# A change to a kernel

A Trainium2 kernel in Tile. Each change is traced through the code before it is run; then its result is given, and at the end why.

## The inputs

From the reference program:

~~~python
D_MODEL = 1024
BATCH = 1
SEQ = 512
DEPTH = 1
N_META = 16
SSM_WIDTH = D_MODEL // 2
SSM_GROUP = 16
SSM_GROUPS = SSM_WIDTH // SSM_GROUP
SSM_STATE = 64
MLSTM_WIDTH = D_MODEL // 2
MLSTM_HEADS = 4
MLSTM_HEAD_DIM = MLSTM_WIDTH // MLSTM_HEADS
MLSTM_CHUNK = 64
QK_CONV = 4
FFN_DIM = 2816
FFN_CONV = 3
NORM_EPS = 1e-6
PAD_LOG_INPUT_GATE = -1e4
IN_WIDTHS = (SSM_WIDTH, MLSTM_WIDTH, MLSTM_WIDTH, MLSTM_WIDTH, MLSTM_WIDTH, MLSTM_HEADS, MLSTM_HEADS, D_MODEL, D_MODEL)
IN_SPLITS = tuple(int(s) for s in np.cumsum(IN_WIDTHS)[:-1])
N_IN = int(sum(IN_WIDTHS))
HEAD_DIM = 64
N_HEADS = D_MODEL // HEAD_DIM
N_MOBA = N_HEADS // 4
N_FOX = (N_HEADS - N_MOBA) // 2
N_DIL = N_HEADS - N_MOBA - N_FOX
N_ALIBI = N_MOBA + N_DIL
MOBA_BLOCK = 256
MOBA_TOPK = 3
MOBA_QCHUNK = 32
FOX_QBLOCK = 128
DIL_PAIRS = ((128, 1), (512, 4), (2048, 16))
DIL_BLOCK = 128
D_FF = 4 * D_MODEL
QKV_COLS = 3 * D_MODEL
FOX_GATE_COLS = N_FOX * HEAD_DIM
W_MOBA = N_MOBA * HEAD_DIM
EPS = 1e-6
def setup_inputs(seed=0):
    out = dict(first_inputs(seed))
    for name, value in second_inputs(seed + 1).items():
        if name != "x":
            out[name + "_2"] = value
    return out
def setup_inputs(seed=0):
    import zlib
    import numpy as np
    out = dict(_drawn_inputs(seed))
    spreads = {}
    factors = {'g_mix_post': 3.292,
     'ssm_lambda_re': 8.0,
     'b_qk_conv': 4.444,
     'g_head_norm': 3.896,
     'g_ffn_pre': 3.214,
     'g_ffn_post': 4.757,
     'b_ffn_conv': 4.746,
     'attn_norm_2': 5.109,
     'b_forget_2': 3.489,
     'q_gain_2': 8.0,
     'k_gain_2': 8.0,
     'out_gain_2': 6.346,
     'mlp_norm_2': 4.356}
    for name, (base, spread) in spreads.items():
        noise = np.random.default_rng([zlib.crc32(name.encode()), seed]).standard_normal(out[name].shape)
        drawn = base * np.exp(spread * noise) if base else spread * noise
        out[name] = __import__('jax').numpy.asarray(drawn.astype(out[name].dtype))
    for name, factor in factors.items():
        out[name] = (out[name] * factor).astype(out[name].dtype)
    return out
~~~

## The kernel

This version passes the check below. Parts that the changes do not touch are left out, as marked.

~~~python
import math
from contextlib import ExitStack
import numpy as np
import concourse.bass as bass
import concourse.tile as tile
from concourse import mybir
from concourse._compat import with_exitstack
F = mybir.dt.float32
R = mybir.dt.float32r
I32 = mybir.dt.int32
AF = mybir.ActivationFunctionType
OP = mybir.AluOpType
PSUM = bass.MemoryType.PSUM
D = 1024
L = 528
S = 512
HF = 258
EPS = 1e-6
NEG = -1e30
G, NP, GH, NCH = 32, 64, 16, 66
VEC = {}
_n = 0
# ... lines 23 to 30 left out
NVEC = _n
# ... lines 32 to 37 left out
    def cols(a):
        a = a.reshape(-1)
        return a.reshape(-1, 128).T
    vec = np.zeros((128, NVEC), f4)
    def put(name, a):
        b, e = VEC[name]
        vec[: a.shape[0], b : b + a.shape[1]] = a
# ... lines 45 to 67 left out
    def tiles(w):
        k, m = w.shape
        return w.reshape(k // 128, 128, m // 128, 128).transpose(2, 1, 0, 3).reshape(m // 128, 128, k)
# ... lines 71 to 88 left out
    def tok(w):
        return w.reshape(8, 128, 256).transpose(1, 0, 2).reshape(128, 2048)
# ... lines 91 to 107 left out
OUT_SHAPE = (8, 128, S)
class Core:
    def __init__(self, tc, ctx, I, O, dbg=False):
# ... lines 111 to 114 left out
        self.cp = ctx.enter_context(tc.tile_pool(name="const", bufs=1))
        self.wp = ctx.enter_context(tc.tile_pool(name="weights", bufs=2))
        self.xp = ctx.enter_context(tc.tile_pool(name="xn", bufs=1))
        self.sp = ctx.enter_context(tc.tile_pool(name="small", bufs=2))
        self.ones = self.cp.tile([128, 1], F, name="ones")
        nc.vector.memset(self.ones, 1.0)
        self.vec = self.cp.tile([128, NVEC], F, name="vec")
        nc.scalar.dma_start(self.vec, I["vec"])
        warm = self.cp.tile([128, 1], F, name="warm")
        nc.scalar.activation(warm, self.ones, AF.Square)
        self.idn = self.cp.tile([128, 128], F, name="idn")
# ... lines 126 to 128 left out
        self.m4 = self.cp.tile([128, 128], F, name="m4")
        self.mB = self.cp.tile([16, 128], F, name="mB")
# ... lines 131 to 134 left out
        self.xh = self.xp.tile([128, 8, L], R, name="xh")
        self.xl = self.xp.tile([128, 8, L], R, name="xl")
    def dump(self, name, hi, lo=None):
        if not self.dbg or "dbg_" + name not in self.O:
            return
        o = self.O["dbg_" + name]
        self.nc.sync.dma_start(o[0], hi.bitcast(F) if lo is not None else hi)
        if lo is not None:
            self.nc.sync.dma_start(o[1], lo.bitcast(F))
    def v(self, name, c=0, n=1, p=128):
        b = VEC[name][0]
        return self.vec[:p, b + c : b + c + n]
    def split_w(self, src, n, eng=None):
        nc = self.nc
        self.wi += 1
        wp = self.wpx if self.wpx is not None and self.wi % 2 else self.wp
        raw = self.wp.tile([128, 1024], F, name="wr", tag="wr", bufs=3)
        nc.sync.dma_start(raw[:, :n], src)
        hi = wp.tile([128, 1024], R, name="wh", tag="wh", bufs=2)
        nc.scalar.copy(hi[:, :n], raw[:, :n])
        lo = wp.tile([128, 1024], R, name="wl", tag="wl", bufs=2)
        (eng or nc.vector).tensor_sub(lo[:, :n], raw[:, :n], hi[:, :n].bitcast(F))
        return hi.rearrange("p (k m) -> p k m", m=128), lo.rearrange("p (k m) -> p k m", m=128)
    def mm3(self, outs, w, kt, xh, xl, first=True, last=True):
        hi, lo = w
        for k in range(kt):
            for t, (a, x) in enumerate(((hi, xh), (hi, xl), (lo, xh))):
                for p, o in enumerate(outs):
                    self.nc.tensor.matmul(o, a[:, k, :], x(k, p), start=first and k == 0 and t == 0,
                                          stop=last and k == kt - 1 and t == 2)
    def rsqrt(self, v, n, out=None):
        nc, sp = self.nc, self.sp
        i = sp.tile([128, n], I32, name="rs_i", tag=f"rs_i{n}")
        nc.vector.tensor_scalar(i, v.bitcast(I32), 1, None, op0=OP.logical_shift_right)
        nc.vector.tensor_scalar(i, i, -1, 0x5F3759DF, op0=OP.mult, op1=OP.add)
        h = sp.tile([128, n], F, name="rs_h", tag=f"rs_h{n}")
        nc.vector.tensor_scalar_mul(h, v, -0.5)
        y = i.bitcast(F)
        a = sp.tile([128, n], F, name="rs_a", tag=f"rs_a{n}")
        for it in range(3):
# ... lines 175 to 177 left out
            y2 = out if last and out is not None else sp.tile([128, n], F, name="rs_y", tag=f"rs_y{n}")
# ... lines 179 to 181 left out
    def tok_rstd(self, ps, acc, starts, scale=1.0 / D):
        nc, n = self.nc, len(starts)
        for i, a in enumerate(acc):
            self.tok_sum(ps, a, starts, i == 0, i == len(acc) - 1)
        return self.tok_finish(ps, n, scale)
    def tok_sum(self, ps, a, starts, first, last):
        for j, s in enumerate(starts):
            self.nc.tensor.matmul(ps[:, j : j + 1], a[:, s : s + 128], self.ones, start=first and j == 0,
                                  stop=last, skip_group_check=True)
    def tok_finish(self, ps, n, scale=1.0 / D):
        nc = self.nc
        v = self.sp.tile([128, n], F, name="ms", tag=f"ms{n}")
        nc.vector.tensor_scalar(v, ps[:, :n], scale, EPS, op0=OP.mult, op1=OP.add)
        return self.rsqrt(v, n)
    def bcast_cols(self, cols, placed):
        for j, o in placed:
            self.nc.tensor.transpose(o, cols[:, j : j + 1].to_broadcast([128, 128]), self.idn)
    def exp_small(self, x, n):
        nc, sp = self.nc, self.sp
        def t(nm, d=F):
            return sp.tile([128, n], d, name=nm, tag=f"{nm}{n}", bufs=1)
# ... lines 203 to 219 left out
HEADTOK = (14, 270)
def mixer(c):
    nc, tc, I = c.nc, c.tc, c.I
    V, A, P = nc.vector, nc.scalar, nc.gpsimd
    xh, xl = c.xh, c.xl
    with ExitStack() as ctx:
        mp = ctx.enter_context(tc.tile_pool(name="mix", bufs=1))
        pd, pm = c.pd, c.pm
        def dense_ps():
            return pd.tile([128, 2, 512], F, name="d", tag="d")
        def misc():
            return pm.tile([128, 512], F, name="m", tag="m")
        hp = ctx.enter_context(tc.tile_pool(name="heads", bufs=1))
        dr = ctx.enter_context(tc.tile_pool(name="restack", bufs=2, space=bass.MemoryType.DRAM))
        fctx = ctx.enter_context(ExitStack())
        fs = fctx.enter_context(tc.tile_pool(name="front", bufs=1))
        ssm = Ssm(c, hp, fs, misc, dr)
        with tc.tile_pool(name="xin", bufs=7, side="right") as xi:
            xts = []
            for k in range(8):
                xt = xi.tile([128, L], F, name="xt")
# ... lines 241 to 246 left out
            for k in range(8):
                sq = xi.tile([128, L], F, name="sq", tag="sq" if k % 4 else f"acc{k}", bufs=2 if k % 4 else 1)
# ... lines 249 to 254 left out
        rstd = mp.tile([128, L], F, name="rstd")
        rst2 = mp.tile([128, 2, HF], F, name="rst2")
# ... lines 257 to 264 left out
        def proj_full(idx, eng=None):
            w = c.split_w(I["w1"][idx], 1024, eng)
            ps = dense_ps()
            c.mm3([ps[:, 0, :264], ps[:, 1, :264]], w, 8,
                  lambda k, p: xh[:, k, 264 * p : 264 * p + 264], lambda k, p: xl[:, k, 264 * p : 264 * p + 264])
            return ps
        def proj_part(src, n=1024, a=None, b=None):
            w = c.split_w(src, n)
            ps = dense_ps()
            if a is None:
                fa = lambda k, p: xh[:, k, HEADTOK[p] : HEADTOK[p] + HF]
                fb = lambda k, p: xl[:, k, HEADTOK[p] : HEADTOK[p] + HF]
            else:
                fa, fb = (lambda k, p: a[:, k, p]), (lambda k, p: b[:, k, p])
            c.mm3([ps[:, 0, :HF], ps[:, 1, :HF]], w, n // 128, fa, fb)
            return ps
        fs2 = fctx.enter_context(tc.tile_pool(name="front2", bufs=1))
# ... lines 282 to 286 left out
        for m in range(4):
            ps = proj_full(m, P)
            u = fs2.tile([128, 8, NCH], F, name="u", tag="sa", bufs=2)
# ... lines 290 to 309 left out
        bp = bctx.enter_context(tc.tile_pool(name="yb", bufs=1))
        ybh = bp.tile([128, 4, 2, HF], R, name="ybh")
        ybl = bp.tile([128, 4, 2, HF], R, name="ybl")
        cctx = ctx.enter_context(ExitStack())
        ml.cp = cctx.enter_context(tc.tile_pool(name="core", bufs=1))
        ml.consts()
        yctx = ctx.enter_context(ExitStack())
        yp = yctx.enter_context(tc.tile_pool(name="ya", bufs=1, side="right"))
        ya = hp.tile([128, 2, 4, 2, HF], R, name="ya", tag="A17")
        yah, yal = ya[:, 0], ya[:, 1]
        mgh = hp.tile([128, 8, 2, HF], R, name="mgh", tag="B18")
        mgl = [None] * 8
        def glu():
# ... lines 323 to 329 left out
            for m in range(4):
                ps = proj_part(I["wglu"][m], 512, yah, yal)
                sg = yp.tile([128, 2, HF], F, name="sg", tag="sg", bufs=2)
# ... lines 333 to 342 left out
        def merge(m):
            sig = []
            for j in range(2):
                ps = proj_part(I["w1"][20 + 2 * m + j])
                sg = hp.tile([128, 2, HF], F, name=f"sg{j}", tag="sig", bufs=6)
# ... lines 348 to 356 left out
            mgl[m] = hp.tile([128, 2, HF], R, name="mgl", tag="qkv", bufs=8)
# ... lines 358 to 377 left out
        c.x1 = y = c.ctx.enter_context(tc.tile_pool(name="resid", bufs=1, side="right")).tile(
            [128, 8, 2, HF], F, name="x1")
        c.wpx = c.fctx.enter_context(tc.tile_pool(name="fweights", bufs=2, side="right"))
        op = ctx.enter_context(tc.tile_pool(name="merge", bufs=2))
# ... lines 382 to 391 left out
        for m in range(8):
            xr = op.tile([128, 2, HF], F, name="xr", tag="xr", bufs=4)
            for p in range(2):
                nc.sync.dma_start(xr[:, p], I["hT"][m][:, HEADTOK[p] : HEADTOK[p] + HF])
            t = op.tile([128, 2, HF], F, name="pt", tag="pt", bufs=2)
# ... lines 397 to 402 left out
        rr = c.xp.tile([128, 2, HF], F, name="ffn_rstd", tag="rrow")
# ... lines 404 to 411 left out
def weave(gens, side=None, extra=()):
    n = len(gens) - len(extra)
    live, once = list(gens[:n]), list(gens[n:])
    while live or once:
        for g in list(live):
            if next(g, live) is live:
                live.remove(g)
        if side is not None:
            next(side, None)
        if once:
            next(once.pop(0))
class SumSq:
    def __init__(self, c, pool, n, count):
        self.c, self.pool, self.n, self.count, self.k = c, pool, n, count, 0
        self.parts = []
    def add(self, y, a=1):
        c = self.c
        if self.k == 0:
            sq = self.pool.tile([128, self.n], F, name="nacc", tag="nacc", bufs=1)
        else:
            sq = self.pool.tile([128, self.n], F, name="nsq", tag="nsq", bufs=2)
        c.nc.scalar.activation(sq if a == 1 else sq.rearrange("p (a b) -> p a b", a=a), y, AF.Square)
        if self.k in (0, self.count - 1):
            self.parts.append(sq)
        else:
            c.nc.gpsimd.tensor_add(self.parts[0], self.parts[0], sq)
        self.k += 1
class PostNorm(SumSq):
    def __init__(self, c, pool, n, count=8):
        super().__init__(c, pool, n, count)
    def finish(self, ps, outs, scale=1.0 / D):
        c = self.c
        n = self.n
        starts = (0, 128, 256, 384) if n == 512 else (0, 128, 256, 384, 388)
        cols = c.tok_rstd(ps, self.parts, starts, scale)
        if n == 512:
            c.bcast_cols(cols, [(j, outs[0][:, 128 * j : 128 * j + 128]) for j in range(4)])
        else:
            c.bcast_cols(cols, [(0, outs[0][:, 0:128]), (1, outs[0][:, 128:256]), (2, outs[0][:, 256:384])])
            c.bcast_cols(cols, [(j, outs[1][:, s - 256 : s - 128]) for j, s in ((2, 256), (3, 384), (4, 388))])
        return cols
class PreNorm(SumSq):
    def __init__(self, c, pool, n, g):
        super().__init__(c, pool, n, 8)
        self.g = g
    def split(self, k, x):
        c, n = self.c, self.n
        nc = c.nc
        h, l = (t[:, k, :n].rearrange("p (a b) -> p a b", a=2) for t in (c.xh, c.xl))
        nc.scalar.activation(h, x, AF.Copy, scale=c.v(self.g, k))
        nc.vector.scalar_tensor_tensor(l, x, c.v(self.g, k), h.bitcast(F), op0=OP.mult, op1=OP.subtract)
        self.add(x, 2)
    def finish(self, ps, starts):
        return self.c.tok_rstd(ps, self.parts, starts)
class Ssm:
    def __init__(self, c, pool, front, misc, dram):
        self.c, self.ss, self.misc, self.dr = c, front, misc, dram
        self.hp = pool
        ss = front
        self.rb = ss.tile([128, 2, G, GH], F, name="ssm_b", tag="t4", bufs=2)
        self.rc = ss.tile([128, 2, G, GH], F, name="ssm_c")
        self.CA = pool.tile([128, G, 9, GH], F, name="CA", tag="B18")
        self.X = pool.tile([128, NCH, 2, G], F, name="X", tag="A17")
        self.Yi = pool.tile([128, G, NCH], F, name="Yi")
        self.AR = pool.tile([128, 2, G], F, name="AR")
        self.AI = pool.tile([128, 2, G], F, name="AI")
        self.U, self.ws = {}, {}
    def pads(self):
        ss, dram = self.ss, self.dr
        z = ss.tile([GH, 896], F, name="z", tag="t4", bufs=2)
        self.c.nc.vector.memset(z, 0.0)
        self.kd = []
        for i in range(2):
            kd = dram.tile([GH, 1920], F, name="kd", tag=f"kd{i}", bufs=1)
            self.c.nc.scalar.dma_start(kd[:, :896], z)
            self.kd.append(kd)
    def load(self):
        nc, I = self.c.nc, self.c.I
        nc.sync.dma_start(self.rb.rearrange("p a g h -> p a (g h)"), I["ssm"][:, 0:2])
        nc.sync.dma_start(self.rc.rearrange("p a g h -> p a (g h)"), I["ssm"][:, 2:4])
    def t32(self, nm, n=G, dt=F):
        return self.ss.tile([128, n], dt, name=nm, tag=f"sm{n}", bufs=13)
    def coeffs(self):
        c, nc, ss = self.c, self.c.nc, self.ss
        V, A = nc.vector, nc.scalar
# ... lines 497 to 520 left out
        pr = ss.tile([128, 9, G], F, name="pr")
        pi = ss.tile([128, 9, G], F, name="pi")
# ... lines 523 to 526 left out
        for lo, n in ((1, 1), (2, 2), (4, 4)):
# ... lines 528 to 531 left out
            m1 = ss.tile([128, 4, G], F, name="m1", tag="cm", bufs=2)
# ... lines 533 to 535 left out
            m2 = ss.tile([128, 4, G], F, name="m2", tag="cm", bufs=2)
# ... lines 537 to 556 left out
        self.BB1 = ss.tile([128, G, GH], F, name="BB1")
        self.BB2 = ss.tile([128, G, GH], F, name="BB2")
        m3 = ss.tile([128, G, GH], F, name="m3", tag="m34")
        def bc(x):
            return x.unsqueeze(2).to_broadcast([128, G, GH])
# ... lines 562 to 564 left out
        m4 = ss.tile([128, G, GH], F, name="m4", tag="m34")
# ... lines 566 to 570 left out
        self.pis = ss.tile([128, 9, G], F, name="pis")
# ... lines 572 to 576 left out
    def powers(self):
        V = self.c.nc.vector
        t = self.fs2.tile([128, 2, 9, G], F, name="cpow", tag="ws", bufs=2)
        self.prs, self.pin = t[:, 0], t[:, 1]
        for o, x, a in ((self.prs, self.pr, self.c.v("sgn")), (self.pin, self.pi, -1.0)):
            V.tensor_scalar_mul(o.rearrange("p e g -> p (e g)"), x.rearrange("p e g -> p (e g)"), a)
    def table(self, eng, out, tmp, x1, x2, p1, p2, gs, e0, ne):
        n = 8
        shp = [128, n, ne, GH]
        def xb(x):
            return x[:, gs : gs + n].unsqueeze(2).to_broadcast(shp)
        def pb(p):
            return p[:, e0 : e0 + ne, gs : gs + n].rearrange("p e g -> p g e").unsqueeze(3).to_broadcast(shp)
        eng.tensor_tensor(tmp, xb(x2), pb(p2), op=OP.mult)
        eng.tensor_tensor(out, xb(x1), pb(p1), op=OP.mult)
        eng.tensor_tensor(out, out, tmp, op=OP.add)
    def prep(self, m, u, eng):
        c, nc, ss, misc = self.c, self.c.nc, self.ss, self.misc
        V, A, P = nc.vector, nc.scalar, nc.gpsimd
        gs = 8 * m
        U = self.U[m] = self.hp.tile([128, 8, NCH], F, name="U", tag="qkv", bufs=8)
        ud = self.dr.tile([8, 128, NCH], F, name="ud", tag="ud")
        nc.scalar.dma_start(ud.rearrange("r p c -> p r c"), u)
        nc.scalar.dma_start(U.rearrange("p g c -> p (g c)"), ud.rearrange("r (h g) c -> (r h) (g c)", g=8))
        wt = (ss.tile([128, 8, 8, GH], F, name="wt", tag="t4", bufs=2) if eng is V else
              self.fs2.tile([128, 8, 8, GH], F, name="wt", tag="tm", bufs=1))
        tmp = (ss if eng is V else self.fs2).tile([128, 8, 8, GH], F, name="tmp", tag="tt" if eng is V else "kt", bufs=1)
        self.table(eng, wt, tmp, self.BB1, self.BB2, self.pr, self.pis, gs, 0, 8)
        ws = self.fs2.tile([128, 8, 128], F, name="ws", tag="ws", bufs=2)
# ... lines 606 to 612 left out
    def inputs(self, m):
        c, nc, misc = self.c, self.c.nc, self.misc
        A = nc.scalar
# ... lines 616 to 622 left out
            def view(b, e):
                return ps[b:e, : 4 * NCH].rearrange("p (g c) -> p g c", c=NCH)
            def xv(b, e, s):
                return self.X[b:e, :, s, g0 : g0 + 4].rearrange("p c g -> p g c")
# ... lines 627 to 629 left out
    def ctable(self, m):
        tmp = self.ss.tile([128, 8, 9, GH], F, name="tmp", tag="t4", bufs=2)
        self.table(self.c.nc.vector, self.CA[:, 8 * m : 8 * m + 8], tmp, self.rc[:, 0], self.rc[:, 1], self.prs, self.pin,
                   8 * m, 0, 9)
    def kernel(self, m):
        c, nc, ss, misc = self.c, self.c.nc, self.ss, self.misc
        V, A, P = nc.vector, nc.scalar, nc.gpsimd
        gs = 8 * m
        U = self.U[m]
        ca = self.CA[:, gs : gs + 8]
        self.ctable(m)
        kt = self.fs2.tile([GH, 128, 8], F, name="kt", tag="kt", bufs=1)
# ... lines 642 to 648 left out
        dm = self.fs2.tile([GH, GH, 8], F, name="dm")
# ... lines 650 to 654 left out
        tm = self.fs2.tile([128, 128, 8], F, name="tm", tag="tm", bufs=1)
# ... lines 656 to 663 left out
    def recur(self):
        P, X = self.c.nc.gpsimd, self.X
        for k in range(1, NCH - 1):
            a = self.hp.tile([128, 2, G], F, name="ra", tag="ra", bufs=2)
            b = self.hp.tile([128, 2, G], F, name="rb", tag="rb", bufs=2)
            P.tensor_tensor(a, self.AR, X[:, k - 1], op=OP.mult)
            P.tensor_tensor(b, self.AI, X[:, k - 1, ::-1], op=OP.mult)
            P.tensor_tensor(a, a, X[:, k], op=OP.add)
            P.tensor_tensor(X[:, k], a, b, op=OP.add)
    def back(self, yp):
        c, nc, misc = self.c, self.c.nc, self.misc
        V, A = nc.vector, nc.scalar
        yas = yp.tile([128, 4, L], F, name="yas")
        for m in range(4):
            gs = 8 * m
            ys = yp.tile([128, 8, NCH], F, name="ys", tag="ys")
# ... lines 680 to 688 left out
            yt = yp.tile([128, 8, NCH], F, name="yt", tag="yt")
            yd = self.dr.tile([8, 128, NCH], F, name="yd", tag="ud")
# ... lines 691 to 696 left out
class Mlstm:
    TS = (0, 128, 256, 384, 400)
    SS = (0, 128, 256, 384, 512)
    PO = (0, 528, 928, 1200, 1344)
    def __init__(self, c, pool, misc, rstd, proj_full, proj_part, rst2):
        self.c, self.hd, self.misc, self.rstd, self.rst2 = c, pool, misc, rstd, rst2
        self.proj_full, self.proj_part = proj_full, proj_part
        self.ready = {}
    def gates(self, pg):
        c, nc, hd, misc = self.c, self.c.nc, self.hd, self.misc
        V, A, P = nc.vector, nc.scalar, nc.gpsimd
        raw = hd.tile([128, 8, 8], F, name="wgr")
        nc.scalar.dma_start(raw.rearrange("p k m -> p (k m)"), c.I["wg"])
        hi = c.wp.tile([128, 8, 128], R, name="wgh", tag="wh", bufs=2)
# ... lines 711 to 720 left out
        self.f = f = hd.tile([4, L], F, name="f", tag="h2", bufs=3)
        self.li = li = hd.tile([4, L], F, name="li", tag="qkv", bufs=8)
# ... lines 723 to 726 left out
    def rows(self, fs2):
        c, nc, hd, misc = self.c, self.c.nc, self.hd, self.misc
        V, A, P = nc.vector, nc.scalar, nc.gpsimd
        def row(nm):
            return hd.tile([4, L], F, name=nm, tag="h2", bufs=3)
        f, li = (fs2.tile([4, L], F, name=nm, tag="sa", bufs=2) for nm in ("f2", "li2"))
# ... lines 733 to 737 left out
        B = hd.tile([4, L], F, name="B", tag="qkv", bufs=8)
        V.tensor_tensor_scan(B, lf, lf, 0.0, op0=OP.add, op1=OP.bypass)
        V.tensor_sub(li, li, B)
        cm = hd.tile([4, L], F, name="cm")
# ... lines 742 to 752 left out
        self.Ac = hd.tile([128, 5, 4], F, name="Ac")
# ... lines 754 to 756 left out
        self.em = hd.tile([128, 5, 4], F, name="em")
        A.activation(self.em.rearrange("p i h -> p (i h)"), ps[:, 32:52], AF.Exp, scale=-1.0)
    def consts(self):
        c, nc, cp = self.c, self.c.nc, self.cp
        self.Vt = cp.tile([128, 5, 132], F, name="Vt")
        nc.vector.memset(self.Vt[:, :, 128:129], 1.0)
        self.m4, self.mB = c.m4, c.mB
    def conv(self, ps, ch, out):
        c, nc, hd = self.c, self.c.nc, self.hd
        V, A, P = nc.vector, nc.scalar, nc.gpsimd
        cv = hd.tile([128, 3 + L], F, name="cv", tag="h2", bufs=3)
        V.memset(cv[:, :3], 0.0)
        V.tensor_mul(cv[:, 3:].rearrange("p (a b) -> p a b", a=2), ps[:, :, :264],
                     self.rstd.rearrange("p (a b) -> p a b", a=2))
        y = hd.tile([128, L], F, name="cy", tag="h2", bufs=3)
        A.activation(y, cv[:, 3:], AF.Identity, scale=c.v("w_qk", 4 * ch + 3), bias=c.v("b_qk", ch))
        for i in (2, 1, 0):
            V.scalar_tensor_tensor(y, cv[:, i : i + L], c.v("w_qk", 4 * ch + i), y, op0=OP.mult, op1=OP.add)
        A.activation(out, y, AF.Silu)
    def proj(self, h):
        c, nc, hd = self.c, self.c.nc, self.hd
        V, A = nc.vector, nc.scalar
        q = hd.tile([128, L], F, name="q", tag="qkv", bufs=8)
        self.conv(self.proj_full(4 + 4 * h), h, q)
        yield
        k = hd.tile([128, L], F, name="k", tag="qkv", bufs=8)
# ... lines 783 to 785 left out
        v = hd.tile([128, L], F, name="v", tag="qkv", bufs=8)
# ... lines 787 to 790 left out
        sg = hd.tile([128, 2, HF], F, name="so", tag="sig", bufs=6)
# ... lines 792 to 794 left out
    def core(self, h, ybh, ybl):
        c, nc, hd, cp, misc = self.c, self.c.nc, self.hd, self.cp, self.misc
        V, A = nc.vector, nc.scalar
# ... lines 798 to 805 left out
        nb = cp.tile([128, L], F, name="nb", tag="nb", bufs=1)
        nm = cp.tile([128, 640], F, name="nm", tag="nm", bufs=1)
# ... lines 808 to 817 left out
        Pt = cp.tile([128, 1472], F, name="Pt", tag="Pt", bufs=1)
        sc = 128.0 ** -0.5
        for i in range(5):
            s, t0 = self.SS[i], (128 * i if i < 4 else 400)
            n, w = min(128, L - s), L - t0
            d = cp.tile([128, L], F, name="dw", tag="dw", bufs=2)
# ... lines 824 to 843 left out
        msn = hd.tile([128, 5], F, name="msn", tag="c5", bufs=8)
        den = hd.tile([128, 5], F, name="den", tag="c5", bufs=8)
        hb = cp.tile([128, 5, 128], F, name="hb", tag="hb", bufs=1)
# ... lines 847 to 851 left out
        r = hd.tile([128, 5], F, name="rr", tag="c5", bufs=8)
# ... lines 853 to 855 left out
        w2 = hd.tile([128, 5], F, name="w2", tag="c5", bufs=8)
# ... lines 857 to 873 left out
def c_log_sigmoid(c, row, f, n):
    V, A = c.nc.vector, c.nc.scalar
    e, w = row("ls_e"), row("ls_w")
    V.scalar_tensor_tensor(e, f, -1.0, f, op0=OP.mult, op1=OP.min)
    A.activation(e, e, AF.Exp)
    V.tensor_scalar_add(w, e, 1.0)
    V.scalar_tensor_tensor(e, w, -1.0, e, op0=OP.add, op1=OP.subtract)
    A.activation(w, w, AF.Ln)
    V.tensor_sub(w, w, e)
    V.scalar_tensor_tensor(e, f, 0.0, w, op0=OP.min, op1=OP.subtract)
    return e
def res(c, m):
    return c.x1[:, m, :, 2:HF]
def res_update(c, pool, m, y, g, rs, pre):
    V = c.nc.vector
    t = pool.tile([128, S], F, name="ru", tag="ru", bufs=2)
    if g is None:
        V.tensor_add(res(c, m), res(c, m), y.rearrange("p (a b) -> p a b", a=2))
    else:
        V.scalar_tensor_tensor(t, y, c.v(g, m), rs, op0=OP.mult, op1=OP.mult)
        c.nc.gpsimd.tensor_add(res(c, m), res(c, m), t.rearrange("p (a b) -> p a b", a=2))
    if pre is not None:
        pre.split(m, res(c, m))
def ffn(c, rr):
    nc, tc, I = c.nc, c.tc, c.I
    V, A, P = nc.vector, nc.scalar, nc.gpsimd
    xh, xl = c.xh, c.xl
    with ExitStack() as ctx:
        fp = ctx.enter_context(tc.tile_pool(name="ffn", bufs=2))
        pd, pm = c.pd, c.pm
        ah = fp.tile([128, 11, S], R, name="ah", bufs=1)
        al = fp.tile([128, 11, S], R, name="al", bufs=1)
        y = fp.tile([128, 8, S], F, name="fy", bufs=1)
        post = PostNorm(c, fp, S)
        def half(x):
            return lambda k, p: x[:, k, HF * p : HF * p + HF]
        def inner(x):
            return lambda k, p: x[:, k, : 2 * HF].rearrange("p (a b) -> p a b", a=2)[:, :, 2:]
        for ch in range(2):
            for j in range(11):
                f = 11 * ch + j
                w = c.split_w(I["wgu"][f, 0], 1024)
                ps = pd.tile([128, 2, 512], F, name="fg", tag="d")
                c.mm3([ps[:, 0, :HF], ps[:, 1, :HF]], w, 8, half(xh), half(xl))
                gs = fp.tile([128, 2, HF], F, name="gs")
                V.tensor_mul(gs, ps[:, :, :HF], rr)
                a = fp.tile([128, 2, 256], F, name="ga")
# ... lines 921 to 926 left out
                ps = pm.tile([128, 512], F, name="fm", tag="m")
                c.mm3([ps.rearrange("p (a b) -> p a b", a=2)], w, 8, inner(xh), inner(xl))
                t = fp.tile([128, 2, 256], F, name="gt")
# ... lines 930 to 934 left out
            for m in range(8):
                ps = pm.tile([128, 512], F, name="fm", tag="m")
# ... lines 937 to 945 left out
        rs = pm.tile([128, 512], F, name="fm", tag="m")
        post.finish(pm.tile([128, 512], F, name="fm", tag="m"), [rs])
# ... lines 948 to 950 left out
        cols = pre.finish(pm.tile([128, 512], F, name="fm", tag="m"), (0, 128, 256, 384))
        keep_rstd(c, cols, pm.tile([128, 512], F, name="fm", tag="m"))
        c.dump("x1", c.x1[:, :, :, 2:])
def keep_rstd(c, cols, ps):
    V, A = c.nc.vector, c.nc.scalar
    c.rcol = c.cp.tile([128, 4], F, name="rcol")
    c.rcol2 = c.cp.tile([128, 4], F, name="rcol2")
    V.tensor_copy(c.rcol, cols)
    V.tensor_mul(c.rcol2, cols, cols)
    c.rrow = c.xp.tile([128, S], F, name="rrow", tag="rrow")
    c.bcast_cols(cols, [(j, ps[:, 128 * j : 128 * j + 128]) for j in range(4)])
    A.copy(c.rrow, ps)
def attn(c):
    nc, tc, I = c.nc, c.tc, c.I
    V, A, P = nc.vector, nc.scalar, nc.gpsimd
    xh, xl = c.xh, c.xl
    with ExitStack() as ctx:
        ap = ctx.enter_context(tc.tile_pool(name="attn", bufs=2))
        pd = ctx.enter_context(tc.tile_pool(name="apd", bufs=3, space=PSUM))
        po_ = ctx.enter_context(tc.tile_pool(name="apo", bufs=1, space=PSUM))
        pm = ctx.enter_context(tc.tile_pool(name="apm", bufs=2, space=PSUM))
        def dense():
            return pd.tile([128, 512], F, name="ad", tag="ad")
        def scores():
            return pm.tile([128, 512], F, name="as", tag="as", bufs=2)
        def turned():
            return pm.tile([128, 512], F, name="at", tag="at", bufs=2)
        oT = {}
        yh = ap.tile([128, 5, S], R, name="yh", bufs=1)
        yl = ap.tile([128, 5, S], R, name="yl", bufs=1)
        identb = ap.tile([128, 128], mybir.dt.bfloat16, name="identb", bufs=1)
        V.tensor_copy(identb, c.idn)
        maskb = ap.tile([128, 128], mybir.dt.bfloat16, name="maskb", bufs=1)
# ... lines 984 to 986 left out
        qg8 = ap.tile([128, 8], F, name="qg8", bufs=1)
        V.tensor_scalar_mul(qg8, c.v("q_gain", 0, 8), 0.125)
        dr = ctx.enter_context(tc.tile_pool(name="cumrow", bufs=1, space=bass.MemoryType.DRAM))
# ... lines 990 to 1004 left out
        def values(ch):
            pss = [dense(), dense()]
            yield from tokproj(I["wqkv"][ch, 2], pss)
            vv = ap.tile([128, 4, 4, 2, 64], R, name="vv", tag="vv", bufs=2)
            for tt in range(4):
                p = pss[tt // 2][:, 256 * (tt % 2) : 256 * (tt % 2) + 256].rearrange("p (h d) -> p h d", d=64)
                A.activation(vv[:, tt, :, 0], p, AF.Copy, scale=c.rcol[:, tt : tt + 1])
                V.scalar_tensor_tensor(vv[:, tt, :, 1], p, c.rcol[:, tt : tt + 1], vv[:, tt, :, 0].bitcast(F),
                                       op0=OP.mult, op1=OP.subtract)
            vs[ch] = vv
            yield
        def qk(ch, s):
            pss = [dense(), dense()]
            yield from tokproj(I["wqkv"][ch, s], pss)
            ms = c.sp.tile([128, 16], F, name="qms", tag="qms")
            o = ap.tile([128, 4, 256], F, name="qn", tag="qn", bufs=3)
            for b in range(2):
                A.copy(o[:, 2 * b : 2 * b + 2].rearrange("p a b -> p (a b)"), pss[b])
                sq = ap.tile([128, 8, 64], F, name="sq", tag="sq", bufs=1)
                ov = o[:, 2 * b : 2 * b + 2].rearrange("p t (h d) -> p (t h) d", d=64)
                P.tensor_mul(sq, ov, ov)
                V.tensor_reduce(ms[:, 8 * b : 8 * b + 8], sq, axis=mybir.AxisListType.X, op=OP.add)
            w = c.sp.tile([128, 16], F, name="qw", tag="qw")
            V.tensor_mul(w.rearrange("p (t h) -> p t h", h=4), ms.rearrange("p (t h) -> p t h", h=4),
                         c.rcol2.unsqueeze(2).to_broadcast([128, 4, 4]))
            V.tensor_scalar(w, w, 1.0 / 64, EPS, op0=OP.mult, op1=OP.add)
            r = c.rsqrt(w, 16)
            V.tensor_mul(ms.rearrange("p (t h) -> p t h", h=4), r.rearrange("p (t h) -> p t h", h=4),
                         c.rcol.unsqueeze(2).to_broadcast([128, 4, 4]))
            for b in range(2):
                ov = o[:, 2 * b : 2 * b + 2].rearrange("p t (h d) -> p (t h) d", d=64)
                V.tensor_mul(ov, ov, ms[:, 8 * b : 8 * b + 8].unsqueeze(2).to_broadcast([128, 8, 64]))
            qn[ch, s] = o
            yield
        st = {}
        def stacks(pair):
            ch, pr = divmod(pair, 2)
            pq, pk = turned(), turned()
            for s, dst in ((0, pq), (1, pk)):
                for tt in range(4):
                    nc.tensor.transpose(dst[:, 128 * tt : 128 * tt + 128],
                                        qn[ch, s][:, tt, 128 * pr : 128 * pr + 128], c.idn)
            for e in range(2):
                me, ot = (slice(0, 64), slice(64, 128)) if e == 0 else (slice(64, 128), slice(0, 64))
                qs = ap.tile([128, S], R, name="qs", tag="qs", bufs=3)
                kh = ap.tile([128, S], R, name="kh", tag="kh", bufs=3)
                kl = ap.tile([128, S], R, name="kl", tag="kl", bufs=3)
                b = VEC["k_gain"][0] + pair
                g = c.vec[me, b : b + 1]
                A.activation(kh[me], pk[me], AF.Copy, scale=g)
                V.scalar_tensor_tensor(kl[me], pk[me], g, kh[me].bitcast(F), op0=OP.mult, op1=OP.subtract)
                nc.scalar.dma_start(kh[ot].bitcast(F), kh[me].bitcast(F))
                nc.scalar.dma_start(kl[ot].bitcast(F), kl[me].bitcast(F))
                g = qg8[me, pair : pair + 1]
                A.activation(qs[me], pq[me], AF.Copy, scale=g)
                V.scalar_tensor_tensor(qs[ot], pq[me], g, qs[me].bitcast(F), op0=OP.mult, op1=OP.subtract)
                st[2 * pair + e] = qs, kh, kl
        off = (0, 128, 384, 768)
        prob = {}
        def softmax(h):
            qs, kh, kl = st.pop(h)
            fox = 4 <= h < 10
            tab = ap.tile([128, S], F, name="tab", tag="tab", bufs=3)
            if fox:
                nc.sync.dma_start(tab, ncum[h - 4 : h - 3].to_broadcast([128, S]))
            else:
                nc.sync.dma_start(tab, I["tab"][h if h < 4 else h - 6])
            p = ap.tile([128, 1280], F, name="p", tag="p", bufs=3)
            mx = c.sp.tile([128, 4], F, name="mx", tag="mx")
            den = c.sp.tile([128, 4], F, name="den", tag="dn")
            for i in range(4):
                n = 128 * (i + 1)
                ps = scores()
                q = qs[:, 128 * i : n]
                nc.tensor.matmul(ps[:, :n], q, kh[:, :n], start=True, stop=False)
                if fox:
                    nc.tensor.matmul(ps[:, 128 * i : n], identb, maskb, start=False, stop=False,
                                     skip_group_check=True)
                nc.tensor.matmul(ps[:, :n], q, kl[:, :n], start=False, stop=True)
                t = tab[:, :n] if fox else tab[:, 384 - 128 * i :]
                V.tensor_tensor_reduce(out=p[:, off[i] : off[i] + n], in0=ps[:, :n], in1=t, scale=1.0, scalar=-3e38,
                                       op0=OP.add, op1=OP.max, accum_out=mx[:, i : i + 1])
                yield
            V.tensor_scalar_mul(mx, mx, -1.0)
            for i in range(4):
                pi = p[:, off[i] : off[i] + 128 * (i + 1)]
                A.activation(pi, pi, AF.Exp, bias=mx[:, i : i + 1], accum_out=den[:, i : i + 1])
            V.reciprocal(den, den)
            for i in range(4):
                pi = p[:, off[i] : off[i] + 128 * (i + 1)]
                P.tensor_scalar(pi, pi, den[:, i : i + 1], 1.0, op0=OP.mult, op1=OP.mult)
            prob[h] = p
            yield
        def mix(h):
            p = prob.pop(h)
            po = po_.tile([128, 512], F, name="ao", tag="ao")
            pair, e = divmod(h, 2)
            vv = vs[h // 4]
            for j in range(4):
                pt = turned()
                n = 512 - 128 * j
                for i in range(j, 4):
                    nc.tensor.transpose(pt[:, 128 * (i - j) : 128 * (i - j) + 128],
                                        p[:, off[i] + 128 * j : off[i] + 128 * j + 128], c.idn)
                ph = ap.tile([128, S], R, name="ph", tag="ph", bufs=2)
                pl = ap.tile([128, S], R, name="pl", tag="pl" if j else "pl0", bufs=2 if j else 1)
                A.copy(ph[:, :n], pt[:, :n])
                V.tensor_sub(pl[:, :n], pt[:, :n], ph[:, :n].bitcast(F))
                yield
                o, a = po[:, 128 * j :], vv[:, j, h % 4].rearrange("p a d -> p (a d)")
                nc.tensor.matmul(o, a, ph[:, :n], start=j == 0, stop=False, skip_group_check=True)
                if j:
                    nc.tensor.matmul(o, a, pl[:, :n], start=False, stop=False, skip_group_check=True)
                else:
                    last = (o, a, pl)
            nc.tensor.matmul(*last, start=False, stop=True, skip_group_check=True)
            r, f = (slice(64 * x, 64 * x + 64) for x in (e, 1 - e))
            t = ap.tile([128, S], F, name="osum", tag="nsq", bufs=2)
            A.copy(t[r], po[f])
            if e == 0:
                oT[pair] = ap.tile([128, S], F, name="oT", tag="oT", bufs=5)
            V.tensor_add(oT[pair][r], po[r], t[r])
            yield
        def normed(b, n, oh, ol):
            post = PostNorm(c, ap, S, n)
            for j in range(n):
                post.add(oT[b + j])
            rs = turned()
            post.finish(turned(), [rs], 1.0 / (128 * n))
            for j in range(n):
                m = b + j
                o = oT.pop(m)
                V.scalar_tensor_tensor(o, o, c.v("out_gain", m), rs, op0=OP.mult, op1=OP.mult)
                if b == 2:
                    P.tensor_mul(o, o, sig[j])
                A.copy(oh[:, m, :S], o)
                V.tensor_sub(ol[:, m, :S], o, oh[:, m, :S].bitcast(F))
        sig = {}
        def slices(ps, w, kt, a, b, step):
            hi, lo = w
            for k in range(kt):
                for t, (x, y) in enumerate(((hi, a), (hi, b), (lo, a))):
                    nc.tensor.matmul(ps, x[:, k], y[:, k, :S], start=k == 0 and t == 0, stop=k == kt - 1 and t == 2)
                if k % step == step - 1 and k < kt - 1:
                    yield
        def gate(m):
            ps = dense()
            yield from slices(ps, c.split_w(I["wgf"][m], 1024), 8, xh, xl, 2)
            sg = ap.tile([128, S], F, name="sgf", tag="sgf", bufs=3)
            V.tensor_mul(sg, ps, c.rrow)
            A.activation(sg, sg, AF.Sigmoid)
            sig[m] = sg
            yield
        def out_part(m):
            ps = dense()
            yield from slices(ps, c.split_w(I["wo2"][m][:, :640], 640), 5, yh, yl, 2)
            V.tensor_add(res(c, m), res(c, m), ps.rearrange("p (a b) -> p a b", a=2))
            yield
        def forget():
            raw = ap.tile([128, 8, 6], F, name="wfr", bufs=1)
            nc.scalar.dma_start(raw.rearrange("p k m -> p (k m)"), I["wf"])
            hi = c.wp.tile([128, 8, 128], R, name="wfh", tag="wh", bufs=2)
            P.memset(hi.bitcast(F), 0.0)
            A.copy(hi[:, :, :6], raw)
            V.tensor_sub(hi[:, :, 64:70], raw, hi[:, :, :6].bitcast(F))
            ps = dense()
            for k in range(8):
                for x in (xh, xl):
                    nc.tensor.matmul(ps, hi[:, k], x[:, k, :S], start=k == 0 and x is xh, stop=k == 7 and x is xl)
            def row(nm):
                return ap.tile([6, S], F, name=nm, tag="sgf", bufs=3)
            f = row("f2")
            A.copy(f, ps[64:70])
            V.tensor_add(f, f, ps[:6])
            V.tensor_mul(f, f, c.rrow[:6])
            V.tensor_scalar_add(f, f, c.v("b_f2", 0, 1, 6))
            lf = c_log_sigmoid(c, row, f, S)
            cum = row("cum")
            V.tensor_tensor_scan(cum, lf, lf, 0.0, op0=OP.add, op1=OP.bypass)
            V.tensor_scalar_mul(cum, cum, -1.0)
            d = dr.tile([6, S], F, name="ncum")
            nc.scalar.dma_start(d, cum)
            return d
        for g in (qk(0, 0), qk(0, 1), values(0)):
            for _ in g:
                pass
        ncum = forget()
        def fillers():
            for ch in range(1, 4):
                yield from qk(ch, 0)
                yield from qk(ch, 1)
                yield from values(ch)
            for m in range(3):
                yield from gate(m)
            for m in range(8):
                yield from out_part(m)
        fill = fillers()
        def run(g):
            if g is not None:
                next(g, None)
        stacks(0)
        lag = 2
        for h in range(16 + lag):
            sm = softmax(h) if h < 16 else None
            mx = mix(h - lag) if h >= lag else None
            for step in range(6):
                if step < 5:
                    run(sm)
                run(mx)
                if h < 16:
                    run(fill)
            if h % 2 and h < 15:
                stacks((h + 1) // 2)
            if h == 3 + lag:
                normed(0, 2, yh, yl)
            if h == 13:
                normed(2, 3, yh, yl)
        normed(5, 3, xh, xl)
        for _ in fill:
            pass
        pre = PreNorm(c, ap, S, "mlp_norm")
        for m in range(8):
            w = c.split_w(I["wo2"][m][:, 640:], 384)
            ps = dense()
            c.mm3([ps], w, 3, lambda k, p: xh[:, 5 + k, :S], lambda k, p: xl[:, 5 + k, :S])
            V.tensor_add(res(c, m), res(c, m), ps.rearrange("p (a b) -> p a b", a=2))
            if m < 5:
                pre.split(m, res(c, m))
        for m in range(5, 8):
            pre.split(m, res(c, m))
        cols = pre.finish(turned(), (0, 128, 256, 384))
        keep_rstd(c, cols, turned())
        c.dump("x2", c.x1[:, :, :, 2:])
def mlp(c):
    nc, tc, I = c.nc, c.tc, c.I
    V, A, P = nc.vector, nc.scalar, nc.gpsimd
    xh, xl = c.xh, c.xl
    with ExitStack() as ctx:
        fp = ctx.enter_context(tc.tile_pool(name="mlp", bufs=3))
        c.wpx = ctx.enter_context(tc.tile_pool(name="mweights", bufs=2))
        pds = [ctx.enter_context(tc.tile_pool(name=f"mpd{i}", bufs=4, space=PSUM)) for i in range(2)]
        count = iter(range(1000))
        def dense():
            i = next(count)
            return pds[i % 2 if i > 3 else 0].tile([128, 512], F, name="mp", tag="mp")
        ah = fp.tile([128, 16, S], R, name="mah", bufs=1)
        al = fp.tile([128, 16, S], R, name="mal", bufs=1)
        for ch in range(2):
            for j in range(16):
                w = c.split_w(I["wup"][16 * ch + j], 1024)
                ps = dense()
                c.mm3([ps], w, 8, lambda k, p: xh[:, k, :S], lambda k, p: xl[:, k, :S])
                t = fp.tile([128, S], F, name="mt")
                V.scalar_tensor_tensor(t, ps, 0.0, c.rrow, op0=OP.max, op1=OP.mult)
                A.activation(t, t, AF.Square)
                A.copy(ah[:, j], t)
                V.tensor_sub(al[:, j], t, ah[:, j].bitcast(F))
            for m in range(8):
                ps = dense()
                for k0 in (0, 8):
                    w = c.split_w(I["wd2"][ch, m][:, 128 * k0 : 128 * k0 + 1024], 1024)
                    c.mm3([ps], w, 8, lambda k, p: ah[:, k0 + k], lambda k, p: al[:, k0 + k],
                          first=k0 == 0, last=k0 == 8)
                pv = ps.rearrange("p (a b) -> p a b", a=2)
                if ch == 0:
                    V.tensor_add(res(c, m), res(c, m), pv)
                else:
                    t = fp.tile([128, 2, 256], F, name="mo")
                    V.tensor_add(t, res(c, m), pv)
                    nc.sync.dma_start(c.O["out"][m], t.rearrange("p a b -> p (a b)"))
@with_exitstack
def build(ctx, tc, I, O, dbg=False, stages=3):
    c = Core(tc, ctx, I, O, dbg)
    with ExitStack() as c.fctx:
        c.pd = c.fctx.enter_context(tc.tile_pool(name="pd", bufs=2, space=PSUM))
        c.pm = c.fctx.enter_context(tc.tile_pool(name="pm", bufs=4, space=PSUM))
        rr = mixer(c)
        if stages == 1:
            return
        ffn(c, rr)
        c.wpx = None
    if stages == 2:
        return
    attn(c)
    mlp(c)
def kernel(**inputs):
    import concourse.bacc as bacc
    from concourse.bass_utils import run_bass_kernel_spmd
    arrays = layout(inputs)
    nc = bacc.Bacc("TRN2", target_bir_lowering=False, num_devices=1)
    I = {k: nc.dram_tensor(f"in_{k}_dram", v.shape, F, kind="ExternalInput").ap() for k, v in arrays.items()}
    O = {"out": nc.dram_tensor("out_0_dram", OUT_SHAPE, F, kind="ExternalOutput").ap()}
    with tile.TileContext(nc, schedule_with_timeline_sim=True) as tc:
        build(tc, I, O)
    r = run_bass_kernel_spmd(nc, [{f"in_{k}_dram": v for k, v in arrays.items()}], core_ids=[0])
    got = r.results[0]["out_0_dram"]
    return np.ascontiguousarray(got.reshape(D, S).T)[None]
~~~

## The check

Each version is built for the chip and then run in the instruction-level simulator with its race detector on. The run must end, and the outputs must be finite and agree with the reference within bounds. A version can fail by a data race, a semaphore race, a deadlock, NaN or inf, wrong values, a read of memory that it has not written, or a refusal by the build. The simulator fills memory that was never written with NaN and refuses most reads of bytes that still belong to an earlier tile. Tile gives a tile its slot at its first write; tiles of one tag take their slots in the order in which the code first writes them, while other ready work may be reordered; a deadlock over slots is found when the kernel is built. The race detector takes semaphore waits and drains, with what follows from them, as order. Queue order serves between TensorE's matmuls and transposes, except in the row-tile case below; on another engine it does not order a compute instruction's write after an earlier compute instruction's read, whatever the distance. It also counts as data races, when nothing orders them, two engines on one PSUM bank and 32-partition quadrant, reads included; two matmuls from different row tiles of one tiling mode into one bank and quadrant; and two Pool instructions in which different Q7 cores both read or both write the same 16 partitions, the cores being counted from each operand's start partition. A wait on an engine's compute instruction covers its earlier compute instructions. Most reads of SBUF or PSUM bytes last written under another tensor's name are refused, padding included.

## Change 1, to the kernel above

~~~diff
--- before.py
+++ after.py
@@ -1203,7 +1203,7 @@
             if g is not None:
                 next(g, None)
         stacks(0)
-        lag = 2
+        lag, done = 2, 0
         for h in range(16 + lag):
             sm = softmax(h) if h < 16 else None
             mx = mix(h - lag) if h >= lag else None
@@ -1211,14 +1211,15 @@
                 if step < 5:
                     run(sm)
                 run(mx)
-                if h < 16:
+                while done < 5.6 * (h + (step + 1) / 6):
                     run(fill)
+                    done += 1
+                    if done == 84:
+                        normed(2, 3, yh, yl)
             if h % 2 and h < 15:
                 stacks((h + 1) // 2)
             if h == 3 + lag:
                 normed(0, 2, yh, yl)
-            if h == 13:
-                normed(2, 3, yh, yl)
         normed(5, 3, xh, xl)
         for _ in fill:
             pass
~~~

### Trace

1. Hunk by hunk.
 - Hunk 1: `lag = 2` becomes `lag, done = 2, 0`, a Python counter.
 - Hunk 2a: one `run(fill)` per step while `h < 16` becomes `while done < 5.6 * (h + (step + 1) / 6)`, also for h=16 and 17. It shifts filler work: tags `qn`, `vv`, `sgf`, `ad`, the weight tags, `sq`, `x1`.
 - Hunk 2b: `normed(2, 3, yh, yl)` moves from the end of h=13 to just after filler call 84. It touches `at`, `nacc`, `nsq`, `oT`, `sig`, and `yh`/`yl` slices 2 to 4.

2. Call counts. At h=0 step 0 the limit is 0.933, so one call; step 5 gives 5.6, so 6 in total. At h=1 step 0 the limit is 6.53, so 7. End of h gives ceil(5.6(h+1)): h=3 23, h=5 34, h=7 45, h=9 56, h=11 68, h=13 79. The limit at h=17 is 100.8, so 101 calls.

3. Is call 84 the right place? `gate` yields at k=1,3,5 and at its end: 4 calls, 12 for three. `out_part` has kt=5 and yields at k=1,3 and the end: 3 calls, 24 in all. The body of `tokproj` is left out. With T yields per use, gates end at call 9(T+1)+12. The earlier code had made 14*6=84 calls before `normed(2...)`, which reads `sig[2]`, so the sum is at most 84. An `out_part` that had reached its k=2 matmul would have read unwritten `yh`; a sum of 83 would need 71 divisible by 9. Thus T+1=8 and the sum is exactly 84. The constant agrees.

4. When does call 84 fall? 83 < 5.6x needs x > 14.821; h=14, step=4 gives 14.833, limit 83.07. `if done == 84` is tested before another `run(fill)`, so call 85, the first of `out_part(0)`, follows the writes of `yh[:, 2..4]`. Slices 0 and 1 were written at h=5.

5. Does `normed(2, 3, ...)` find its inputs? It takes `oT[2..4]`, heads 4 to 9; `mix(9)` ran at h=11. `sig[0..2]` are set by call 84. Both are present.

6. Do slower fillers miss a dictionary read? `stacks(2)` at the end of h=3 needs 16 calls, 23 made; `stacks(4)` at h=7 needs 40, 45 made; `stacks(6)` at h=11 needs 64, 68 made. `vs[1]` at h=6 needs 24, 34 made; `vs[2]` at h=10 needs 48, 56 made; `vs[3]` at h=14 needs 72, 79 made. No KeyError.

7. `qn`, bufs=3: the fourth tile, (1,1), is first written at call 16, x > 2.68, so h=2. It takes the slot of (0,0), last read by `stacks(1)` at the end of h=1. Tile (2,1), call 40, lands at h=6 after `stacks(3)` at h=5. Tile (3,1), call 64, lands at h=11 after `stacks(5)` at h=9. `vv`, bufs=2: call 48 is at h=8, with heads 0 to 3 mixed by h=5; call 72 is at h=12, with heads 4 to 7 mixed by h=9. No wait points forward.

8. Can `normed` in mid-head deadlock on `at`, two banks? At h=14 step 4, `mix(12)` has made its fifth call: all four `pt` tiles were copied and subtracted before their yields, and `po` was read by `A.copy(t[r], po[f])` and `V.tensor_add`. `normed` takes two `turned()` tiles, and all their readers are emitted before it returns. `mix(13)` then takes the freed slots. `softmax` uses tag `as`.

9. `oT`, bufs=5: pair 6 was first written just before, in the slot of pair 1, freed by `normed(0, 2, ...)` at h=5. Live are 2,3,4,5,6, exactly five. Pair 7 is first written at h=16, after `normed(2...)` frees pair 2. `nsq`: the osum tile is consumed inside its step; the square at k=1 is read by the Pool add, the one at k=2 by `tok_sum`. `nacc` keeps its order, and `sgf` gets no later tile.

10. Fillers at h=16 and 17: calls go up to 101 of 108. They read `yh`, `yl` and weights and add into `x1`. The remaining 7 run after `normed(5, 3, xh, xl)`, which writes `xh[:, 5..7]`; only finished gates and projections read `xh` earlier, and Tile tracks that write after read. `run(None)` returns harmlessly.

11. Races: no operand, engine or pool changes, so Tile still derives the semaphores from tile accesses. The shared tags are released in the new code order as well, and space is unchanged.

12. Weighing: the riskiest new access is `out_part` reading `yh[:, 2..4]` right after the moved `normed`; `if done == 84` inside the loop closes it. The residual doubt is the unseen `tokproj`, bounded by step 3. The forecast is a pass.

Verdict before the run: it passes the check (chance of passing: 93 in 100).

### Result

The version passed the check.

## Why change 1 passed

A near version read memory that it had not written, or went out of bounds:

~~~text
RuntimeError: Attempt to read data for sbuf tensor yh_8295 (id: 990) accessed memory that's potentially conflicting with
  - ah_5210 (line 904, id: 652)
~~~

From that version to this one:

~~~diff
--- before.py
+++ after.py
@@ -1215,10 +1215,10 @@
                     run(fill)
                     done += 1
+                    if done == 84:
+                        normed(2, 3, yh, yl)
             if h % 2 and h < 15:
                 stacks((h + 1) // 2)
             if h == 3 + lag:
                 normed(0, 2, yh, yl)
-            if h == 15:
-                normed(2, 3, yh, yl)
         normed(5, 3, xh, xl)
         for _ in fill:
~~~

The riskiest access is `out_part`, whose matmuls read `y[:, k, :S]` from `yh` and `yl` for k = 0 to 4. `normed(0, 2, yh, yl)` writes slices 0 and 1, and only `normed(2, 3, yh, yl)` writes 2 to 4.

Tile orders a read after a write already emitted and cannot supply one that the Python emits later. The rule comes from the code's emission order plus the check on bytes of an earlier tile.

By the count, the fillers before `out_part(0)` take 84 calls: nine `qk`/`values` generators of 8, then three gates of 4. The 8 is inferred, because `tokproj` is left out. Call 84 falls in h=14, step 4. `if done == 84` emits the normalisation there, before call 85; call 86 is the first to read slice 2.

The near version had the same pacing but ran the normalisation after all steps of h=15, when 90 calls had been made. Calls 86, 87, 89 and 90 then read slices of `yh` not yet written; calls 85 and 88 read only slices 0 and 1. Its message, a read of `yh_8295` conflicting with `ah_5210`, is that read: the bytes still belonged to the FFN's `ah`. The message does not name the slice; slice 2 is the likely one.

On a chip. No chip run of this version is shown, and a pass in the simulator leaves that open.

The trace in hindsight. The forecast was right. Steps 3 and 4 decided it: the count of 84 and the place of call 84 before the first `out_part`. Recounted: ceil(5.6(h+1)) gives 79 after h=13 and 90 after h=15, 83/5.6 is 14.82, and 101 of 108 calls come before the drain. The `qn`, `vv` and `oT` slot counts also hold. Step 3 rested on the left-out `tokproj`, inferred from the passing code's 14*6 calls on the assumption of equal yields per use; steps 6 and 7 inherit that. The pass settles the doubt that step 12 kept about this schedule, and the near version's failure supports the count, since its 90 calls reached `out_part` too early.

To carry over. When filler generators are re-paced against a fixed piece of work, count the calls up to the first filler that reads that work's output. Check that the write is emitted before that call, since Tile orders a read after a write only if that write is already emitted.
